# A change to a kernel

A Trainium2 kernel in Tile. Each change is traced through the code before it is run; then its result is given, and at the end why.

## The inputs

From the reference program:

~~~python
D_MODEL = 2048
BATCH = 1
SEQ = 256
DEPTH = 1
CHUNK = 64
Q_BLOCK = 128
FOX_HEADS = 8
FOX_HEAD_DIM = 128
FOX_WIDTH = FOX_HEADS * FOX_HEAD_DIM
CONV_WIDTH = 1024
CONV_K = 3
N_BRANCHES = 2
PLE_DIM = 256
N_GROUPS = 4
EXPERTS_PER_GROUP = 8
N_EXPERTS = N_GROUPS * EXPERTS_PER_GROUP
TOP_K_IN_GROUP = 2
EXPERT_FF = 512
NORM_EPS = 1e-6
IN_COLS = 3 * FOX_WIDTH + FOX_HEADS + 3 * CONV_WIDTH + N_BRANCHES * D_MODEL
kernel_name = "hybrid_fox_shortconv_hiermoe_block"
_drawn_inputs = setup_inputs
def setup_inputs(seed: int = 0) -> dict:
    key = jax.random.key(seed)
    ks = jax.random.split(key, 20)
    f32 = jnp.float32
    D, L = D_MODEL, DEPTH
    nrm = lambda k, shape, fan_in: jax.random.normal(k, shape, f32) * (fan_in ** -0.5)
    gain = lambda k, shape: 1.0 + 0.01 * jax.random.normal(k, shape, f32)
    return {
        "x": jax.random.normal(ks[0], (BATCH, SEQ, D), f32),
        "p": jax.random.normal(ks[1], (DEPTH, BATCH, SEQ, PLE_DIM), f32),
        "g_mix": gain(ks[2], (L, D)),
        "w_in": nrm(ks[3], (L, D, IN_COLS), D),
        "b_f": jax.random.uniform(ks[4], (L, FOX_HEADS), f32, 1.0, 4.0),
        "conv_w": nrm(ks[5], (L, CONV_K, CONV_WIDTH), CONV_K),
        "w_branch_a": nrm(ks[6], (L, FOX_WIDTH, D), FOX_WIDTH),
        "w_branch_b": nrm(ks[7], (L, CONV_WIDTH, D), CONV_WIDTH),
        "w_out": nrm(ks[8], (L, D, D), D),
        "g_ffn": gain(ks[9], (L, D)),
        "w_router_group": nrm(ks[10], (L, D, N_GROUPS), D),
        "b_router_group": 0.01 * jax.random.normal(ks[11], (L, N_GROUPS), f32),
        "w_router_expert": nrm(ks[12], (L, D, N_EXPERTS), D),
        "b_router_expert": 0.01 * jax.random.normal(ks[13], (L, N_EXPERTS), f32),
        "w_gate_up": nrm(ks[14], (L, N_EXPERTS, D, 2 * EXPERT_FF), D),
        "w_down": nrm(ks[15], (L, N_EXPERTS, EXPERT_FF, D), EXPERT_FF),
        "g_ple": gain(ks[16], (L, D)),
        "w_ple_gate": nrm(ks[17], (L, D, D), D),
        "w_ple_proj": nrm(ks[18], (L, PLE_DIM, D), PLE_DIM),
        "g_final": gain(ks[19], (D,)),
    }
def setup_inputs(seed=0):
    import zlib
    import numpy as np
    out = dict(_drawn_inputs(seed))
    spreads = {}
    factors = {'g_mix': 3.024,
     'g_ffn': 4.388,
     'b_router_group': 6.888,
     'b_router_expert': 8.0,
     'g_ple': 8.0,
     'g_final': 5.838}
    for name, (base, spread) in spreads.items():
        noise = np.random.default_rng([zlib.crc32(name.encode()), seed]).standard_normal(out[name].shape)
        drawn = base * np.exp(spread * noise) if base else spread * noise
        out[name] = __import__('jax').numpy.asarray(drawn.astype(out[name].dtype))
    for name, factor in factors.items():
        out[name] = (out[name] * factor).astype(out[name].dtype)
    return out
~~~

## The kernel

This version passes the check below. Parts that the changes do not touch are left out, as marked.

~~~python
from contextlib import ExitStack
import concourse.bass as bass
import concourse.tile as tile
from concourse import mybir
from concourse._compat import with_exitstack
F32 = mybir.dt.float32
FR = mybir.dt.float32r
BF = mybir.dt.bfloat16
I32 = mybir.dt.int32
U32 = mybir.dt.uint32
AF = mybir.ActivationFunctionType
OP = mybir.AluOpType
AX = mybir.AxisListType
P = 128
T = 256
NT = 2
D = 2048
KD = D // P
H = 8
FW = 1024
CW = 1024
NG = 4
EPG = 8
NE = 32
FF = 512
PD = 256
CAP = 32
EPS = 1e-6
BIG = 1024.0
NEG = -1.0e30
LOOK = 3
@with_exitstack
def block_kernel(
    ctx: ExitStack,
    tc: tile.TileContext,
    x, p, g_mix, w_in, b_f, conv_w, w_branch_a, w_branch_b, w_out, g_ffn,
    w_router_group, b_router_group, w_router_expert, b_router_expert,
    w_gate_up, w_down, g_ple, w_ple_gate, w_ple_proj, g_final, out,
):
    nc = tc.nc
    V, S, G, PE, SY = nc.vector, nc.scalar, nc.gpsimd, nc.tensor, nc.sync
    const = ctx.enter_context(tc.tile_pool(name="const", bufs=1))
    small = ctx.enter_context(tc.tile_pool(name="small", bufs=2))
    blocks = ctx.enter_context(tc.tile_pool(name="blocks", bufs=1))
    ev = ctx.enter_context(tc.tile_pool(name="ev", bufs=2))
    psum = ctx.enter_context(tc.tile_pool(name="psum", bufs=4, space=bass.MemoryType.PSUM))
    ctx.enter_context(tc.manual_schedule())
    uid = [0]
    def nm(s):
        uid[0] += 1
        return f"{s}_{uid[0]}"
    def acc():
        return psum.tile([P, 512], F32, name=nm("acc"), tag="acc")
    def tmp():
        return psum.tile([P, 512], F32, name=nm("tmp"), tag="tmp")
    def blk(b, shape, dt=F32):
        return blocks.tile(shape, dt, name=nm(f"b{b}"), tag=f"b{b}")
    xs = [blk(21 + t, [P, D]) for t in range(NT)]
    xr = x.rearrange("o (t p) d -> p (o t) d", p=P)
    def load_x(c):
        for t in range(NT):
            SY.dma_start(out=xs[t][:, c * 512:(c + 1) * 512], in_=xr[:, t, c * 512:(c + 1) * 512])
    load_x(0)
    jp = const.tile([P, P], I32, name="jp")
    G.iota(jp, pattern=[[1, P]], base=0, channel_multiplier=-1)
    ident = const.tile([P, P], F32, name="ident")
    V.tensor_scalar(ident, jp, 0.0, None, op0=OP.is_equal)
    gp = const.tile([72, P], F32, name="gp")
    S.dma_start(out=gp[0:16, :], in_=g_mix.rearrange("o (c p) -> (o c) p", p=P))
    S.dma_start(out=gp[16:32, :], in_=g_ffn.rearrange("o (c p) -> (o c) p", p=P))
    S.dma_start(out=gp[32:48, :], in_=g_ple.rearrange("o (c p) -> (o c) p", p=P))
    S.dma_start(out=gp[48:72, :], in_=conv_w.rearrange("o j (c p) -> (o j c) p", p=P))
    bfb = const.tile([P, H], F32, name="bfb")
    rb = const.tile([P, NG + NE], F32, name="rb")
    wr = const.tile([P, KD, NG + NE], F32, name="wr")
    pTt = const.tile([P, 2, T], F32, name="pTt")
    gps = tmp()
    PE.transpose(gps[:, 0:72], gp, ident[0:72, 0:72])
    gc = const.tile([P, 72], F32, name="gc")
    V.tensor_copy(gc, gps[:, 0:72])
    tri = const.tile([P, P], F32, name="tri")
    V.tensor_scalar(tri, jp, 0.0, None, op0=OP.is_ge)
    ones = const.tile([P, P], F32, name="ones")
    V.memset(ones, 1.0)
    ntri = const.tile([P, T], F32, name="ntri")
    V.tensor_scalar(ntri[:, 0:P], jp, 0.0, -1.0, op0=OP.is_ge, op1=OP.mult)
    V.memset(ntri[:, P:T], -1.0)
    mask = const.tile([P, P], F32, name="mask")
    V.tensor_scalar(mask, jp, 0.0, NEG, op0=OP.is_gt, op1=OP.mult)
    strib = const.tile([P, P], BF, name="strib")
    V.tensor_scalar(strib, jp, 0.0, None, op0=OP.is_gt)
    onesb = const.tile([P, P], BF, name="onesb")
    V.memset(onesb, 1.0)
    iof = const.tile([P, NE], F32, name="iof")
    G.iota(iof, pattern=[[1, NE]], base=0, channel_multiplier=0, allow_small_or_imprecise_dtypes=True)
    iob = const.tile([P, CAP], F32, name="iob")
    V.tensor_scalar(iob, iof[:, 0:CAP], -BIG, None, op0=OP.add)
    LG = const.tile([P, NT, 8], F32, name="LG")
    V.memset(LG, NEG)
    def rms(dst, parts):
        n = parts.shape[-1]
        ms = small.tile([P, NT], F32, name=nm("ms"), tag="ms")
        V.reduce_sum(ms, parts, axis=AX.X)
        V.tensor_scalar(ms, ms, 1.0 / D, EPS, op0=OP.mult, op1=OP.add)
        sq = small.tile([P, NT], F32, name=nm("sq"), tag="sq")
        S.activation(sq, ms, AF.Sqrt)
        V.reciprocal(dst, sq)
        t1 = small.tile([P, NT], F32, name=nm("t1"), tag="t1")
        V.tensor_mul(t1, dst, dst)
        V.tensor_mul(t1, t1, ms)
        V.tensor_scalar(t1, t1, -0.5, 1.5, op0=OP.mult, op1=OP.add)
        V.tensor_mul(dst, dst, t1)
    def split(h, l, src, scale=None):
        if scale is None:
            S.activation(h, src, AF.Copy)
            V.tensor_sub(l, src, h.bitcast(F32))
        else:
            S.activation(h, src, AF.Copy, scale=scale)
            V.scalar_tensor_tensor(l, src, scale, h.bitcast(F32), op0=OP.mult, op1=OP.subtract)
    fillers = []
    def pump(n=1):
        while n > 0 and fillers:
            try:
                next(fillers[0])
                n -= 1
            except StopIteration:
                fillers.pop(0)
    def drain():
        while fillers:
            pump()
    def rotate(lst):
        lst.append(lst.pop(0))
        return lst[-1]
    EARLY = [2, 3, 8, 9, 10, 11, 12, 13]
    free = EARLY + [18, 19, 20, 14, 15, 16, 17, 6, 7, 0, 1]
    def rot_blk(shape):
        return blk(rotate(free), shape)
    def retire(*bs):
        for b in bs:
            free.remove(b)
    class Experts:
        def __init__(self, alloc):
            self.alloc = alloc
            self.q = []
            self.n = 0
        def load_to(self, n):
            while self.n < min(n, 12 * NE):
                e, c = divmod(self.n, 12)
                if c < 8:
                    wt = self.alloc([P, 2, 2 * FF])
                    SY.dma_start(out=wt, in_=w_gate_up[0, e, 2 * c * P:(2 * c + 2) * P, :].rearrange(
                        "(k p) n -> p k n", p=P))
                else:
                    wt = self.alloc([P, D])
                    SY.dma_start(out=wt, in_=w_down[0, e, (c - 8) * P:(c - 7) * P, :])
                self.q.append(wt)
                self.n += 1
        def get(self, n):
            self.load_to(n + 1)
            return self.q.pop(0)
    ex1 = Experts(rot_blk)
    class Gemm:
        def __init__(self, spool, load):
            self.sp = spool
            self.load = load
            self.halves = []
            self.ns = 0
            self.nl = 0
            self.i = 0
            self.cur = {}
        def add(self, src, col, n, ks, acts, evac, before=None):
            cell = {}
            for k in range(0, ks, 2):
                self.halves.append((src, col, n, ks, k, acts, evac, before, cell))
        def load_to(self, j):
            while self.nl < min(j, len(self.halves)):
                src, col, n, ks, k, acts, evac, before, cell = self.halves[self.nl]
                if k % 4 == 0:
                    w = self.load([P, 4, n])
                    SY.dma_start(out=w, in_=src[0, k * P:(k + 4) * P, col:col + n].rearrange(
                        "(k p) n -> p k n", p=P))
                    cell[k] = w
                self.nl += 1
        def split_to(self, j):
            self.load_to(j)
            while self.ns < min(j, len(self.halves)):
                src, col, n, ks, k, acts, evac, before, cell = self.halves[self.ns]
                w = cell[k - k % 4]
                sb = self.sp([P, 2, 2, n])
                split(sb[:, 0], sb[:, 1], w[:, k % 4:k % 4 + 2, :])
                self.cur[self.ns] = sb
                self.ns += 1
        def run(self, upto=None, per=1):
            end = len(self.halves) if upto is None else upto
            while self.i < end:
                i = self.i
                src, col, n, ks, k, acts, evac, before, cell = self.halves[i]
                self.split_to(i + 1)
                if k == 0:
                    if before:
                        before()
                    cell["ps"] = [acc() for _ in range(NT)]
                self.split_to(i + 1 + LOOK)
                sb = self.cur.pop(i)
                for kk in range(2):
                    for t in range(NT):
                        ah, al = acts(k + kk, t)
                        o = cell["ps"][t][:, 0:n]
                        PE.matmul(o, ah, sb[:, 0, kk, :], start=(k + kk == 0), stop=False)
                        PE.matmul(o, ah, sb[:, 1, kk, :], start=False, stop=False)
                        PE.matmul(o, al, sb[:, 0, kk, :], start=False, stop=(k + kk == ks - 1))
                if k + 2 == ks:
                    evac(cell["ps"])
                self.i += 1
                if ks == KD and src is w_out and self.i % 3 == 0:
                    ex1.load_to(min(ex1.n + 1, len(EARLY)))
                pump(per)
    def pairs(h, l):
        return lambda k, t: (h[:, k, t * P:(t + 1) * P], l[:, k, t * P:(t + 1) * P])
    HT_H, HT_L = (0, 1), (2, 3)
    MG = ((4, 5), (6, 7))
    RING = [18, 19, 20]
    SPLIT = [14, 15, 16, 17]
    def ring(shape):
        return blk(rotate(RING), shape)
    def sblk(shape):
        return blk(rotate(SPLIT), shape, FR)
    r1 = const.tile([P, NT], F32, name="r1")
    rq = const.tile([P, NT], F32, name="rq")
    r2 = const.tile([P, NT], F32, name="r2")
    ss1 = const.tile([P, NT, 4], F32, name="ss1")
    ss2 = const.tile([P, NT, 4], F32, name="ss2")
    rps = None
    if True:
        hTh = [blk(b, [P, 8, T], FR) for b in HT_H]
        hTl = [blk(b, [P, 8, T], FR) for b in HT_L]
        def hact(k, t):
            sl = slice(t * P, (t + 1) * P)
            return hTh[k // 8][:, k % 8, sl], hTl[k // 8][:, k % 8, sl]
        g = Gemm(sblk, ring)
        def make_h(c4):
            for c in range(4 * c4, 4 * c4 + 4, 2):
                pv = tmp().rearrange("p (c t) -> p c t", c=2)
                for cc in range(2):
                    for t in range(NT):
                        PE.transpose(pv[:, cc, t * P:(t + 1) * P], xs[t][:, (c + cc) * P:(c + cc + 1) * P], ident)
                for cc in range(2):
                    split(hTh[c // 8][:, c % 8 + cc, :], hTl[c // 8][:, c % 8 + cc, :], pv[:, cc, :], gc[:, c + cc:c + cc + 1])
        qT = blk(4, [P, H, T])
        kT = blk(5, [P, H, T])
        vs = blk(6, [P, NT, FW])
        fs = small.tile([P, NT, H], F32, name="fs", tag="fs", bufs=1)
        ath = blk(8, [P, H, T], FR)
        atl = blk(9, [P, H, T], FR)
        bmh = blk(10, [P, H, T], FR)
        bml = blk(11, [P, H, T], FR)
        def norm1():
            for t in range(NT):
                for c in range(4):
                    jk = ev.tile([P, 512], F32, name=nm("jk"), tag="lg")
                    S.activation(jk, xs[t][:, c * 512:(c + 1) * 512], AF.Square, accum_out=ss1[:, t, c:c + 1])
                    if c % 2:
                        yield
            rms(r1, ss1)
            V.tensor_scalar(rq, r1, float(P) ** -0.5, None, op0=OP.mult)
            yield
        def late_loads():
            G.dma_start(out=bfb, in_=b_f.broadcast_to([P, H]))
            G.dma_start(out=rb[:, 0:NG], in_=b_router_group.broadcast_to([P, NG]))
            G.dma_start(out=rb[:, NG:], in_=b_router_expert.broadcast_to([P, NE]))
            G.dma_start(out=wr[:, :, 0:NG], in_=w_router_group.rearrange("o (k p) c -> p (o k) c", p=P))
            G.dma_start(out=wr[:, :, NG:], in_=w_router_expert.rearrange("o (k p) c -> p (o k) c", p=P))
            G.dma_start(out=psb, in_=p.rearrange("l o (t p) c -> p (l o t) c", p=P))
            yield
            for t in range(NT):
                pt = tmp()
                for c in range(2):
                    PE.transpose(pt[:, c * P:(c + 1) * P], psb[:, t, c * P:(c + 1) * P], ident)
                V.tensor_copy(pTt[:, :, t * P:(t + 1) * P], pt[:, 0:2 * P].rearrange("p (c t) -> p c t", c=2))
                yield
        psb = blk(13, [P, NT, PD])
        fillers.append(norm1())
        fillers.append(late_loads())
        def scaled(dst, ps, r, n=512):
            S.activation(dst[:, 0, :], ps[0][:, 0:n], AF.Copy, scale=r[:, 0:1])
            V.tensor_scalar(dst[:, 1, :], ps[1][:, 0:n], r[:, 1:2], None, op0=OP.mult)
        def qk_evac(dst, j, r):
            def f(ps):
                sbt = blk(12, [P, NT, 512])
                scaled(sbt, ps, r)
                def gen():
                    yield
                    for t in range(NT):
                        pt = tmp().rearrange("p (h t) -> p h t", h=4)
                        for h in range(4):
                            PE.transpose(pt[:, h, :], sbt[:, t, h * P:(h + 1) * P], ident)
                        V.tensor_copy(dst[:, 4 * j:4 * j + 4, t * P:(t + 1) * P], pt)
                        yield
                fillers.append(gen())
            return f
        for j in range(2):
            g.add(w_in, j * 512, 512, KD, hact, qk_evac(qT, j, rq))
        for j in range(2):
            g.add(w_in, FW + j * 512, 512, KD, hact, qk_evac(kT, j, r1))
        def attention():
            z = fs
            ab = small.tile([P, NT, H], F32, name="ab", tag="ab", bufs=1)
            S.activation(ab, z, AF.Abs)
            S.activation(ab, ab, AF.Exp, scale=-1.0)
            S.activation(ab, ab, AF.Ln, bias=1.0)
            lf = small.tile([P, NT, H], F32, name="lf", tag="lf", bufs=1)
            V.scalar_tensor_tensor(lf, z, 0.0, ab, op0=OP.min, op1=OP.subtract)
            yield
            cp = tmp()
            PE.matmul(cp[:, 0:H], tri, lf[:, 0, :], start=True, stop=True)
            PE.matmul(cp[:, H:2 * H], ones, lf[:, 0, :], start=True, stop=False)
            PE.matmul(cp[:, H:2 * H], tri, lf[:, 1, :], start=False, stop=True)
            cs = small.tile([P, NT, H], F32, name="cs", tag="cs", bufs=1)
            V.tensor_copy(cs, cp[:, 0:2 * H].rearrange("p (t h) -> p t h", t=NT))
            yield
            ncB = blk(7, [P, H, T])
            mb = mask[:, None, :].to_broadcast([P, 2, P])
            for h2 in range(0, H, 2):
                pn = tmp().rearrange("p (h t) -> p h t", h=2)
                for h in range(2):
                    PE.matmul(pn[:, h, :], lf[:, 0, h2 + h:h2 + h + 1].to_broadcast([P, P]), ntri,
                              start=True, stop=False)
                    PE.matmul(pn[:, h, P:T], lf[:, 1, h2 + h:h2 + h + 1].to_broadcast([P, P]), ntri[:, 0:P],
                              start=False, stop=True)
                S.activation(ncB[:, h2:h2 + 2, 0:P], pn[:, :, 0:P], AF.Copy)
                V.tensor_add(ncB[:, h2:h2 + 2, P:T], pn[:, :, P:T], mb)
                yield
            def logits(h):
                pl = tmp()
                PE.matmul(pl[:, 0:P], qT[:, h, 0:P], kT[:, h, 0:P], start=True, stop=True)
                PE.matmul(pl[:, P:P + T], qT[:, h, P:T], kT[:, h, :], start=True, stop=True)
                lg = ev.tile([P, 384], F32, name=nm("lg"), tag="lg")
                V.scalar_tensor_tensor(lg[:, 0:P], pl[:, 0:P], cs[:, 0, h:h + 1], ncB[:, h, 0:P],
                                       op0=OP.add, op1=OP.add)
                V.tensor_add(lg[:, 0:P], lg[:, 0:P], mask)
                V.scalar_tensor_tensor(lg[:, P:384], pl[:, P:384], cs[:, 1, h:h + 1], ncB[:, h, :],
                                       op0=OP.add, op1=OP.add)
                m = small.tile([P, 4], F32, name=nm("m"), tag="m")
                V.reduce_max(m[:, 0:1], lg[:, 0:P], axis=AX.X, negate=True)
                V.reduce_max(m[:, 1:2], lg[:, P:384], axis=AX.X, negate=True)
                S.activation(lg[:, 0:P], lg[:, 0:P], AF.Exp, bias=m[:, 0:1], accum_out=m[:, 2:3])
                S.activation(lg[:, P:384], lg[:, P:384], AF.Exp, bias=m[:, 1:2], accum_out=m[:, 3:4])
                V.reciprocal(m[:, 2:4], m[:, 2:4])
                V.tensor_scalar(lg[:, 0:P], lg[:, 0:P], m[:, 2:3], None, op0=OP.mult)
                V.tensor_scalar(lg[:, P:384], lg[:, P:384], m[:, 3:4], None, op0=OP.mult)
                return lg
            def ptrans(lg):
                pt = tmp()
                for i in range(3):
                    PE.transpose(pt[:, i * P:(i + 1) * P], lg[:, i * P:(i + 1) * P], ident)
                ptb = ev.tile([P, 384], F32, name=nm("pt"), tag="pt")
                S.activation(ptb, pt[:, 0:384], AF.Copy)
                return ptb
            def pv(h, ptb):
                po = tmp()
                PE.matmul(po[:, 0:T], vs[:, 0, h * P:(h + 1) * P], ptb[:, 0:T], start=True, stop=False)
                PE.matmul(po[:, P:T], vs[:, 1, h * P:(h + 1) * P], ptb[:, T:384], start=False, stop=True)
                split(ath[:, h, :], atl[:, h, :], po[:, 0:T])
# ... lines 364 to 375 left out
            def f(ps):
                n = 344 if j < 2 else 336
                for t in range(NT):
                    o = vs[:, t, j * 344:j * 344 + n]
                    if t == 0:
                        S.activation(o, ps[t][:, 0:n], AF.Copy, scale=r1[:, t:t + 1])
                    else:
                        V.tensor_scalar(o, ps[t][:, 0:n], r1[:, t:t + 1], None, op0=OP.mult)
                    if j == 2:
                        V.scalar_tensor_tensor(fs[:, t, :], ps[t][:, n:344], r1[:, t:t + 1], bfb,
                                               op0=OP.mult, op1=OP.add)
                if j == 2:
                    fillers.append(attention())
# ... lines 389 to 394 left out
        GA = C0 + CW
        GB = GA + D
        conv = {}
        def u_evac(j):
            def f(ps):
                ub = blk(12, [P, 2, NT, 512])
                scaled(ub[:, 0], ps, r1)
                conv["u"] = ub
            return f
        def cg_evac(j):
            def f(ps):
                us = conv["u"][:, 0]
                for t in range(NT):
                    V.scalar_tensor_tensor(us[:, t, :], ps[t], r1[:, t:t + 1], us[:, t, :],
                                           op0=OP.mult, op1=OP.mult)
                zy = blk(13, [P, 2, 4, T])
                zT, yT = zy[:, 0], zy[:, 1]
                conv["y"] = yT
                def gen():
                    yield
                    for t in range(NT):
                        pt = tmp().rearrange("p (h t) -> p h t", h=4)
                        for h in range(4):
                            PE.transpose(pt[:, h, :], us[:, t, h * P:(h + 1) * P], ident)
                        S.activation(zT[:, :, t * P:(t + 1) * P], pt, AF.Copy)
                        yield
                    for c in range(4):
                        w = [gc[:, 48 + 8 * k + 4 * j + c:49 + 8 * k + 4 * j + c] for k in range(3)]
                        V.tensor_scalar(yT[:, c, :], zT[:, c, :], w[2], None, op0=OP.mult)
                        V.scalar_tensor_tensor(yT[:, c, 1:T], zT[:, c, 0:T - 1], w[1], yT[:, c, 1:T],
                                               op0=OP.mult, op1=OP.add)
                        V.scalar_tensor_tensor(yT[:, c, 2:T], zT[:, c, 0:T - 2], w[0], yT[:, c, 2:T],
                                               op0=OP.mult, op1=OP.add)
                        if c % 2:
                            yield
                fillers.insert(0, gen())
            return f
        def bg_evac(j):
            def f(ps):
                sbt = conv["u"][:, 1]
                scaled(sbt, ps, r1)
                yT = conv["y"]
                def gen():
                    yield
                    for t in range(NT):
                        pt = tmp().rearrange("p (h t) -> p h t", h=4)
                        for h in range(4):
                            PE.transpose(pt[:, h, :], sbt[:, t, h * P:(h + 1) * P], ident)
                        sl = slice(t * P, (t + 1) * P)
                        V.tensor_mul(yT[:, :, sl], pt, yT[:, :, sl])
                        split(bmh[:, 4 * j:4 * j + 4, sl], bml[:, 4 * j:4 * j + 4, sl], yT[:, :, sl])
                        yield
                fillers.insert(0, gen())
# ... lines 448 to 454 left out
        def gate_evac(which):
            def f(ps):
                if which == "a":
                    sig["t"] = blk(12, [P, 2, NT, 512])
                sg = sig["t"][:, "ab".index(which)]
                for t in range(NT):
                    S.activation(sg[:, t, :], ps[t], AF.Sigmoid, scale=r1[:, t:t + 1])
                sig[which] = sg
            return f
        def a_evac(ps):
            sg = sig["a"]
            for t in range(NT):
                V.tensor_mul(sg[:, t, :], ps[t], sg[:, t, :])
        def b_evac(n):
            def f(ps):
                sa, sb_ = sig["a"], sig["b"]
                for t in range(NT):
                    V.tensor_mul(sb_[:, t, :], ps[t], sb_[:, t, :])
                    V.tensor_add(sa[:, t, :], sa[:, t, :], sb_[:, t, :])
                def gen():
                    yield
                    for t in range(NT):
                        pt = tmp().rearrange("p (h t) -> p h t", h=4)
                        for h in range(4):
                            PE.transpose(pt[:, h, :], sa[:, t, h * P:(h + 1) * P], ident)
                        mh, ml = merged[n // 2]
                        c0 = 4 * (n % 2)
                        split(mh[:, c0:c0 + 4, t * P:(t + 1) * P], ml[:, c0:c0 + 4, t * P:(t + 1) * P], pt)
                        yield
                fillers.insert(0, gen())
            return f
        def alloc_merged():
            drain()
            for i, bb in enumerate(MG):
                merged[i] = tuple(blk(b, [P, H, T], FR) for b in bb)
        aact = pairs(ath, atl)
        bact = pairs(bmh, bml)
        for n in range(4):
            g.add(w_in, GA + n * 512, 512, KD, hact, gate_evac("a"))
            g.add(w_in, GB + n * 512, 512, KD, hact, gate_evac("b"))
            g.add(w_branch_a, n * 512, 512, H, aact, a_evac, alloc_merged if n == 0 else None)
            g.add(w_branch_b, n * 512, 512, H, bact, b_evac(n))
        def mact(k, t):
            mh, ml = merged[k // 8]
            return mh[:, k % 8, t * P:(t + 1) * P], ml[:, k % 8, t * P:(t + 1) * P]
        x1g = {}
        def o_evac(n):
            def f(ps):
                sl = slice(n * 512, (n + 1) * 512)
                for t in range(NT):
                    V.tensor_add(xs[t][:, sl], ps[t], xs[t][:, sl])
                for t in range(NT):
                    jk = ev.tile([P, 512], F32, name=nm("jk"), tag="lg")
                    S.activation(jk, xs[t][:, sl], AF.Square, accum_out=ss2[:, t, n:n + 1])
                def gen():
                    nonlocal rps
                    if n == 0:
                        rps = tmp()
                    if n % 2 == 0:
                        x1g["t"] = blk(n // 2, [P, 8, T])
                    xg_ = x1g["t"][:, 4 * (n % 2):4 * (n % 2) + 4, :]
                    if n < 3:
                        yield
                    for t in range(NT):
                        pt = tmp().rearrange("p (h t) -> p h t", h=4)
                        for h in range(4):
                            PE.transpose(pt[:, h, :], xs[t][:, (4 * n + h) * P:(4 * n + h + 1) * P], ident)
                        V.tensor_mul(xg_[:, :, t * P:(t + 1) * P], pt,
                                     gc[:, 16 + 4 * n:20 + 4 * n].unsqueeze(2).to_broadcast([P, 4, P]))
                        yield
                    for h in range(4):
                        k = 4 * n + h
                        PE.matmul(rps[0:NG + NE, 0:T], wr[:, k, :], xg_[:, h, :], start=(k == 0), stop=(k == KD - 1))
                        if h % 2:
                            yield
                fillers.append(gen())
            return f
        for n in range(4):
            g.add(w_out, n * 512, 512, KD, mact, o_evac(n), drain if n == 0 else None)
        for c in range(4):
            g.load_to(2 * c + 1)
            if c < 3:
                load_x(c + 1)
            make_h(c)
            g.split_to(c + 1)
        g.run()
        drain()
        rms(r2, ss2)
        lT = small.tile([NG + NE, T], F32, name="lT", tag="lT", bufs=1)
        V.tensor_copy(lT, rps[0:NG + NE, 0:T])
        pr = tmp()
        for t in range(NT):
            PE.transpose(pr[:, t * 36:(t + 1) * 36], lT[:, t * P:(t + 1) * P], ident[0:36, 0:36])
        LE = small.tile([P, NT, NE], F32, name="LE", tag="LE", bufs=1)
        for t in range(NT):
            V.scalar_tensor_tensor(LG[:, t, 0:NG], pr[:, t * 36:t * 36 + NG], r2[:, t:t + 1], rb[:, 0:NG],
                                   op0=OP.mult, op1=OP.add)
            V.scalar_tensor_tensor(LE[:, t, :], pr[:, t * 36 + NG:(t + 1) * 36], r2[:, t:t + 1], rb[:, NG:],
                                   op0=OP.mult, op1=OP.add)
    gm8 = small.tile([P, NT, 8], F32, name="gm8", tag="gm8", bufs=1)
    gi8 = small.tile([P, NT, 8], U32, name="gi8", tag="gi8", bufs=1)
    for t in range(NT):
        V.max(gm8[:, t, :], LG[:, t, :])
        V.max_index(gi8[:, t, :], gm8[:, t, :], LG[:, t, :])
    gif = small.tile([P, NT, 1], F32, name="gif", tag="gif", bufs=1)
    V.tensor_copy(gif, gi8[:, :, 0:1])
    pen = small.tile([P, NT, NG], F32, name="pen", tag="pen", bufs=1)
    V.tensor_tensor(pen, iof[:, None, 0:NG].to_broadcast([P, NT, NG]), gif.to_broadcast([P, NT, NG]),
                    op=OP.not_equal)
    V.tensor_scalar(pen, pen, NEG, None, op0=OP.mult)
# ... lines 565 to 567 left out
    v8 = small.tile([P, NT, 8], F32, name="v8", tag="v8", bufs=1)
    i8 = small.tile([P, NT, 8], U32, name="i8", tag="i8", bufs=1)
# ... lines 570 to 572 left out
    i2 = small.tile([P, NT, 2], F32, name="i2", tag="i2", bufs=1)
    V.tensor_copy(i2, i8[:, :, 0:2])
    M1 = small.tile([P, NT, NE], F32, name="M1", tag="M1", bufs=1)
    M2 = small.tile([P, NT, NE], F32, name="M2", tag="M2", bufs=1)
    Mb = small.tile([P, NT, NE], BF, name="Mb", tag="Mb", bufs=1)
# ... lines 578 to 585 left out
    pos = const.tile([P, NT, NE], F32, name="pos")
# ... lines 587 to 591 left out
    mx = small.tile([P, 1], F32, name="mx", tag="mx", bufs=1)
    V.reduce_max(mx, cn[:, 0:NE], axis=AX.X)
    ge = small.tile([P, 8], F32, name="ge", tag="ge", bufs=1)
    V.tensor_scalar(ge, iof[:, 0:8], float(CAP), mx[:, 0:1], op0=OP.mult, op1=OP.is_lt)
    nrf = small.tile([P, 1], F32, name="nrf", tag="nrf", bufs=1)
    V.reduce_sum(nrf, ge, axis=AX.X)
    nri = const.tile([P, 1], I32, name="nri")
    V.tensor_copy(nri, nrf)
    iob4 = iob[:, None, :].to_broadcast([P, 4, CAP])
    Wt = const.tile([P, NT, NE], F32, name="Wt")
    def weights():
        gm = small.tile([P, NT], F32, name="gm", tag="gm", bufs=1)
        V.tensor_scalar(gm, gm8[:, :, 0], -1.0, None, op0=OP.mult)
        vm = small.tile([P, NT], F32, name="vm", tag="vm", bufs=1)
        V.tensor_scalar(vm, v8[:, :, 0], -1.0, None, op0=OP.mult)
        sm = small.tile([P, NT, 2], F32, name="sm", tag="sm", bufs=1)
        eg = small.tile([P, NT, 8], F32, name="eg", tag="eg", bufs=1)
        ee = small.tile([P, NT, NE], F32, name="ee", tag="ee", bufs=1)
        pk = small.tile([P, NT, 2], F32, name="pk", tag="pk", bufs=1)
# ... lines 611 to 616 left out
        den = small.tile([P, NT, 1], F32, name="den", tag="den", bufs=1)
        V.reduce_sum(den, pk, axis=AX.X)
        V.reciprocal(den, den)
        V.tensor_tensor(pk, pk, sm[:, :, 0:1].to_broadcast([P, NT, 2]), op=OP.mult)
        V.tensor_tensor(pk, pk, den.to_broadcast([P, NT, 2]), op=OP.mult)
# ... lines 622 to 624 left out
    x2 = [None, None]
    def quad_sel(q):
        SS = ev.tile([P, 2, NT, 4, CAP], F32, name=nm("SS"), tag="lg")
        Sq, Sr = SS[:, 0], SS[:, 1]
        for t in range(NT):
            V.tensor_tensor(Sq[:, t], pos[:, t, 4 * q:4 * q + 4].unsqueeze(2).to_broadcast([P, 4, CAP]), iob4,
                            op=OP.is_equal)
            V.tensor_scalar(Sr[:, t], Sq[:, t], r2[:, t:t + 1], None, op0=OP.mult)
        return Sq, Sr
    def gather(xg, Sr, c4):
        ps = tmp().rearrange("p (c s) -> p c s", c=4)
        for c in range(4):
            k = 4 * c4 + c
            for t in range(NT):
                PE.matmul(ps[:, c, :], xs[t][:, k * P:(k + 1) * P], Sr[:, t].rearrange("p e s -> p (e s)"),
                          start=(t == 0), stop=(t == 1))
        V.tensor_mul(xg[:, 4 * c4:4 * c4 + 4, :], ps,
                     gc[:, 16 + 4 * c4:20 + 4 * c4].unsqueeze(2).to_broadcast([P, 4, P]))
    def quad_wsel(Sq, q):
        SwT = small.tile([P, T], F32, name=nm("SwT"), tag="SwT", bufs=1)
        ps = tmp()
        for t in range(NT):
            Sw = small.tile([P, 4, CAP], F32, name=nm("Sw"), tag="Sw", bufs=1)
            V.tensor_tensor(Sw, Sq[:, t], Wt[:, t, 4 * q:4 * q + 4].unsqueeze(2).to_broadcast([P, 4, CAP]),
                            op=OP.mult)
            PE.transpose(ps[:, t * P:(t + 1) * P], Sw.rearrange("p e s -> p (e s)"), ident)
        V.tensor_copy(SwT, ps[:, 0:T])
        return SwT
    def gate_up(e, i, xg, c, gu, ex):
        wt = ex.get(12 * e + c)
        for kk in range(2):
            k = 2 * c + kk
            wv = wt[:, kk, :].rearrange("p (a b) -> p a b", a=2)
            for j in range(4):
                PE.matmul(gu[32 * j:32 * j + 32, 0:2 * P], xg[:, k, CAP * i:CAP * i + CAP],
                          wv[:, :, P * j:P * j + P], start=(k == 0), stop=(k == KD - 1), tile_position=(0, 32 * j))
    def hidden(gu):
        hh = ev.tile([P, 2, P], F32, name=nm("hh"), tag="pt")
        sg, hT = hh[:, 0], hh[:, 1]
        S.activation(sg, gu[:, 0:P], AF.Sigmoid)
        V.tensor_mul(sg, gu[:, 0:P], sg)
        V.tensor_mul(sg, gu[:, P:2 * P], sg)
        ph = tmp()
        PE.transpose(ph[:, 0:P], sg, ident)
        S.activation(hT, ph[:, 0:P], AF.Copy)
        return hT
    def down(e, i, hT, y4, ex):
        py = acc()
        for f in range(4):
            wt = ex.get(12 * e + 8 + f)
            for c in range(4):
                PE.matmul(py[32 * c:32 * c + 32, :], hT[:, 32 * f:32 * f + 32], wt[:, 512 * c:512 * c + 512],
                          start=(f == 0), stop=(f == 3), tile_position=(0, 32 * c))
        for c in range(4):
            o = y4[CAP * i:CAP * i + CAP, 512 * c:512 * c + 512]
            if c % 2 == 0:
                S.activation(o, py[32 * c:32 * c + 32, :], AF.Copy)
            else:
                V.tensor_copy(o, py[32 * c:32 * c + 32, :])
    def combine(SwT, y4, base):
        for c in range(4):
            sl = slice(512 * c, 512 * c + 512)
            for t in range(NT):
                ps = acc()
                PE.matmul(ps, SwT[:, t * P:(t + 1) * P], y4[:, sl], start=True, stop=True)
                V.tensor_add(x2[t][:, sl], ps, base[t][:, sl])
    ss3 = const.tile([P, NT, 4], F32, name="ss3")
    ss4 = const.tile([P, NT, 4], F32, name="ss4")
    r3 = const.tile([P, NT], F32, name="r3")
    r4 = const.tile([P, NT], F32, name="r4")
    ppl = []
    def ple_proj():
        ws = []
        for c in range(2):
            wt = rot_blk([P, D])
            SY.dma_start(out=wt, in_=w_ple_proj[0, c * P:(c + 1) * P, :])
            ws.append(wt)
        for t in range(NT):
            ppl.append(blk(12 + t, [P, D]))
            for n in range(4):
                ps = acc()
                for c in range(2):
                    PE.matmul(ps, pTt[:, c, t * P:(t + 1) * P], ws[c][:, 512 * n:512 * n + 512],
                              start=(c == 0), stop=(c == 1))
                S.activation(ppl[t][:, 512 * n:512 * n + 512], ps, AF.Copy)
    def experts(ex, first):
        for q in range(8):
# ... lines 712 to 715 left out
            for i in range(4):
# ... lines 717 to 729 left out
                hT = hidden(gu)
                if first and q == 0 and i == 0:
                    weights()
                if i == 0:
                    SwT = quad_wsel(Sq, q)
                if first and q == 7 and i == 1:
                    ple_proj()
                down(e, i, hT, y4, ex)
            if first and q == 0:
                x2[:] = [blk(t, [P, D]) for t in range(NT)]
                combine(SwT, y4, xs)
            else:
                combine(SwT, y4, x2)
    experts(ex1, True)
    gfb = blk(6, [P, D])
    S.dma_start(out=gfb, in_=g_final.rearrange("(o d) -> o d", o=1).broadcast_to([P, D]))
    xT = {}
    def xact(k, t):
        xh, xl = xT[k // 8]
        return xh[:, k % 8, t * P:(t + 1) * P], xl[:, k % 8, t * P:(t + 1) * P]
    PG = [2, 3, 8, 9, 10, 11, 7]
    g2 = Gemm(sblk, lambda sh: blk(rotate(PG), sh))
    def p_evac(n):
        def f(ps):
            sl = slice(512 * n, 512 * n + 512)
            for t in range(NT):
                sg = ev.tile([P, 512], F32, name=nm("sgp"), tag="lg")
                S.activation(sg, ps[t], AF.Sigmoid, scale=r3[:, t:t + 1])
                V.tensor_mul(sg, sg, ppl[t][:, sl])
                V.tensor_add(x2[t][:, sl], x2[t][:, sl], sg)
                S.activation(sg, x2[t][:, sl], AF.Square, accum_out=ss4[:, t, n:n + 1])
        return f
    for n in range(4):
        g2.add(w_ple_gate, n * 512, 512, KD, xact, p_evac(n))
    g2.load_to(2 * len(PG))
    g2.split_to(LOOK + 1)
    nr = nc.values_load(nri[0:1, 0:1], min_val=1, max_val=8)
    with tc.For_i(1, nr, 1):
        V.tensor_scalar(pos, pos, -float(CAP), None, op0=OP.add)
        experts(Experts(ring), False)
    PG += RING
    for i in range(2):
        xT[i] = (blk(4 + i, [P, 8, T], FR), blk(21 + i, [P, 8, T], FR))
    def ple_in(c4):
        for t in range(NT):
            sl = slice(c4 * 512, (c4 + 1) * 512)
            jk = ev.tile([P, 512], F32, name=nm("jk"), tag="lg")
            S.activation(jk, x2[t][:, sl], AF.Square, accum_out=ss3[:, t, c4:c4 + 1])
        for c in range(4 * c4, 4 * c4 + 4, 2):
            pv = tmp().rearrange("p (c t) -> p c t", c=2)
            for cc in range(2):
                for t in range(NT):
                    PE.transpose(pv[:, cc, t * P:(t + 1) * P], x2[t][:, (c + cc) * P:(c + cc + 1) * P], ident)
            for cc in range(2):
                xh, xl = xT[(c + cc) // 8]
                split(xh[:, (c + cc) % 8, :], xl[:, (c + cc) % 8, :], pv[:, cc, :], gc[:, 32 + c + cc:33 + c + cc])
    for c4 in range(4):
        ple_in(c4)
    rms(r3, ss3)
    g2.run()
    rms(r4, ss4)
    orr = out.rearrange("o (t p) d -> p (o t) d", p=P)
    for t in range(NT):
        for h in range(2):
            sl = slice(h * 1024, (h + 1) * 1024)
            V.scalar_tensor_tensor(x2[t][:, sl], x2[t][:, sl], r4[:, t:t + 1], gfb[:, sl], op0=OP.mult, op1=OP.mult)
            SY.dma_start(out=orr[:, t, sl], in_=x2[t][:, sl])
_INS = ["x", "p", "g_mix", "w_in", "b_f", "conv_w", "w_branch_a", "w_branch_b", "w_out", "g_ffn",
        "w_router_group", "b_router_group", "w_router_expert", "b_router_expert",
        "w_gate_up", "w_down", "g_ple", "w_ple_gate", "w_ple_proj", "g_final"]
def kernel(**inputs):
    import numpy as _np
# ... lines 802 to 804 left out
    from concourse.bass_utils import run_bass_kernel_spmd as _run
    nc = _bacc.Bacc("TRN2", target_bir_lowering=False, num_devices=1)
    arrays, args = {}, []
    for name in _INS:
        a = _np.ascontiguousarray(inputs[name])
        arrays[f"in_{name}_dram"] = a
        args.append(nc.dram_tensor(f"in_{name}_dram", a.shape, _mybir.dt.from_np(a.dtype), kind="ExternalInput").ap())
    args.append(nc.dram_tensor("out_0_dram", (1, T, D), _mybir.dt.float32, kind="ExternalOutput").ap())
# ... lines 813 to 817 left out
~~~

## The check

Each version is built for the chip and then run in the instruction-level simulator with its race detector on. The run must end, and the outputs must be finite and agree with the reference within bounds. A version can fail by a data race, a semaphore race, a deadlock, NaN or inf, wrong values, a read of memory that it has not written, or a refusal by the build. The simulator fills memory that was never written with NaN and refuses most reads of bytes that still belong to an earlier tile. Tile gives a tile its slot at its first write; tiles of one tag take their slots in the order in which the code first writes them, while other ready work may be reordered; a deadlock over slots is found when the kernel is built. The race detector takes semaphore waits and drains, with what follows from them, as order. Queue order serves between TensorE's matmuls and transposes, except in the row-tile case below; on another engine it does not order a compute instruction's write after an earlier compute instruction's read, whatever the distance. It also counts as data races, when nothing orders them, two engines on one PSUM bank and 32-partition quadrant, reads included; two matmuls from different row tiles of one tiling mode into one bank and quadrant; and two Pool instructions in which different Q7 cores both read or both write the same 16 partitions, the cores being counted from each operand's start partition. A wait on an engine's compute instruction covers its earlier compute instructions. Most reads of SBUF or PSUM bytes last written under another tensor's name are refused, padding included.

## Change 1, to the kernel above

~~~diff
--- before.py
+++ after.py
@@ -43,6 +43,7 @@
     small = ctx.enter_context(tc.tile_pool(name="small", bufs=2))
     blocks = ctx.enter_context(tc.tile_pool(name="blocks", bufs=1))
     ev = ctx.enter_context(tc.tile_pool(name="ev", bufs=2))
+    dram = ctx.enter_context(tc.tile_pool(name="dram", bufs=1, space=bass.MemoryType.DRAM))
     psum = ctx.enter_context(tc.tile_pool(name="psum", bufs=4, space=bass.MemoryType.PSUM))
     ctx.enter_context(tc.manual_schedule())
     uid = [0]
@@ -60,16 +61,16 @@
     def load_x(c):
         for t in range(NT):
             SY.dma_start(out=xs[t][:, c * 512:(c + 1) * 512], in_=xr[:, t, c * 512:(c + 1) * 512])
+    gp = const.tile([72, P], F32, name="gp")
+    SY.dma_start(out=gp[0:16, :], in_=g_mix.rearrange("o (c p) -> (o c) p", p=P))
+    S.dma_start(out=gp[16:32, :], in_=g_ffn.rearrange("o (c p) -> (o c) p", p=P))
+    S.dma_start(out=gp[32:48, :], in_=g_ple.rearrange("o (c p) -> (o c) p", p=P))
+    S.dma_start(out=gp[48:72, :], in_=conv_w.rearrange("o j (c p) -> (o j c) p", p=P))
     load_x(0)
     jp = const.tile([P, P], I32, name="jp")
     G.iota(jp, pattern=[[1, P]], base=0, channel_multiplier=-1)
     ident = const.tile([P, P], F32, name="ident")
     V.tensor_scalar(ident, jp, 0.0, None, op0=OP.is_equal)
-    gp = const.tile([72, P], F32, name="gp")
-    S.dma_start(out=gp[0:16, :], in_=g_mix.rearrange("o (c p) -> (o c) p", p=P))
-    S.dma_start(out=gp[16:32, :], in_=g_ffn.rearrange("o (c p) -> (o c) p", p=P))
-    S.dma_start(out=gp[32:48, :], in_=g_ple.rearrange("o (c p) -> (o c) p", p=P))
-    S.dma_start(out=gp[48:72, :], in_=conv_w.rearrange("o j (c p) -> (o j c) p", p=P))
     bfb = const.tile([P, H], F32, name="bfb")
     rb = const.tile([P, NG + NE], F32, name="rb")
     wr = const.tile([P, KD, NG + NE], F32, name="wr")
@@ -131,8 +132,8 @@
     def rotate(lst):
         lst.append(lst.pop(0))
         return lst[-1]
-    EARLY = [2, 3, 8, 9, 10, 11, 12, 13]
-    free = EARLY + [18, 19, 20, 14, 15, 16, 17, 6, 7, 0, 1]
+    EARLY = [1, 2, 3, 8, 9, 10, 11, 12, 13, 20]
+    free = EARLY + [18, 19, 14, 15, 16, 17, 6, 7, 0]
     def rot_blk(shape):
         return blk(rotate(free), shape)
     def retire(*bs):
@@ -212,7 +213,9 @@
                 if k + 2 == ks:
                     evac(cell["ps"])
                 self.i += 1
-                if ks == KD and src is w_out and self.i % 3 == 0:
+                if src is w_out and 20 in RING and self.nl >= len(self.halves) - 26:
+                    RING.remove(20)
+                if src is w_out and self.i % 3 == 0:
                     ex1.load_to(min(ex1.n + 1, len(EARLY)))
                 pump(per)
     def pairs(h, l):
@@ -265,12 +268,14 @@
             V.tensor_scalar(rq, r1, float(P) ** -0.5, None, op0=OP.mult)
             yield
         def late_loads():
-            G.dma_start(out=bfb, in_=b_f.broadcast_to([P, H]))
-            G.dma_start(out=rb[:, 0:NG], in_=b_router_group.broadcast_to([P, NG]))
-            G.dma_start(out=rb[:, NG:], in_=b_router_expert.broadcast_to([P, NE]))
-            G.dma_start(out=wr[:, :, 0:NG], in_=w_router_group.rearrange("o (k p) c -> p (o k) c", p=P))
-            G.dma_start(out=wr[:, :, NG:], in_=w_router_expert.rearrange("o (k p) c -> p (o k) c", p=P))
-            G.dma_start(out=psb, in_=p.rearrange("l o (t p) c -> p (l o t) c", p=P))
+            for _ in range(6):
+                yield
+            SY.dma_start(out=bfb, in_=b_f.broadcast_to([P, H]))
+            SY.dma_start(out=rb[:, 0:NG], in_=b_router_group.broadcast_to([P, NG]))
+            SY.dma_start(out=rb[:, NG:], in_=b_router_expert.broadcast_to([P, NE]))
+            SY.dma_start(out=wr[:, :, 0:NG], in_=w_router_group.rearrange("o (k p) c -> p (o k) c", p=P))
+            SY.dma_start(out=wr[:, :, NG:], in_=w_router_expert.rearrange("o (k p) c -> p (o k) c", p=P))
+            SY.dma_start(out=psb, in_=p.rearrange("l o (t p) c -> p (l o t) c", p=P))
             yield
             for t in range(NT):
                 pt = tmp()
@@ -305,8 +310,11 @@
         def attention():
             z = fs
             ab = small.tile([P, NT, H], F32, name="ab", tag="ab", bufs=1)
-            S.activation(ab, z, AF.Abs)
+            V.tensor_scalar(ab, z, -1.0, None, op0=OP.mult)
+            V.tensor_tensor(ab, ab, z, op=OP.max)
+            yield
             S.activation(ab, ab, AF.Exp, scale=-1.0)
+            yield
             S.activation(ab, ab, AF.Ln, bias=1.0)
             lf = small.tile([P, NT, H], F32, name="lf", tag="lf", bufs=1)
             V.scalar_tensor_tensor(lf, z, 0.0, ab, op0=OP.min, op1=OP.subtract)
@@ -319,16 +327,20 @@
             V.tensor_copy(cs, cp[:, 0:2 * H].rearrange("p (t h) -> p t h", t=NT))
             yield
             ncB = blk(7, [P, H, T])
-            mb = mask[:, None, :].to_broadcast([P, 2, P])
-            for h2 in range(0, H, 2):
-                pn = tmp().rearrange("p (h t) -> p h t", h=2)
-                for h in range(2):
-                    PE.matmul(pn[:, h, :], lf[:, 0, h2 + h:h2 + h + 1].to_broadcast([P, P]), ntri,
-                              start=True, stop=False)
-                    PE.matmul(pn[:, h, P:T], lf[:, 1, h2 + h:h2 + h + 1].to_broadcast([P, P]), ntri[:, 0:P],
-                              start=False, stop=True)
-                S.activation(ncB[:, h2:h2 + 2, 0:P], pn[:, :, 0:P], AF.Copy)
-                V.tensor_add(ncB[:, h2:h2 + 2, P:T], pn[:, :, P:T], mb)
+            crow = dram.tile([H, T], F32, name="crow")
+            ct = tmp()
+            PE.matmul(ct[0:H, 0:T], lf[:, 0, :], ntri, start=True, stop=False)
+            PE.matmul(ct[0:H, P:T], lf[:, 1, :], ntri[:, 0:P], start=False, stop=True)
+            cts = small.tile([H, T], F32, name="cts", tag="cts", bufs=1)
+            V.tensor_copy(cts, ct[0:H, 0:T])
+            SY.dma_start(out=crow, in_=cts)
+            SY.dma_start(out=ncB, in_=crow.rearrange("h t -> (h t)").rearrange("(o n) -> o n", o=1).broadcast_to(
+                [P, H * T]).rearrange("p (h t) -> p h t", h=H))
+            for _ in range(4):
+                yield
+            for h4 in range(0, H, 4):
+                V.tensor_add(ncB[:, h4:h4 + 4, P:T], ncB[:, h4:h4 + 4, P:T],
+                             mask[:, None, :].to_broadcast([P, 4, P]))
                 yield
             def logits(h):
                 pl = tmp()
@@ -510,9 +522,8 @@
                     nonlocal rps
                     if n == 0:
                         rps = tmp()
-                    if n % 2 == 0:
-                        x1g["t"] = blk(n // 2, [P, 8, T])
-                    xg_ = x1g["t"][:, 4 * (n % 2):4 * (n % 2) + 4, :]
+                        x1g["t"] = blk(0, [P, 2, 4, T])
+                    xg_ = x1g["t"][:, n % 2]
                     if n < 3:
                         yield
                     for t in range(NT):
@@ -530,13 +541,14 @@
                 fillers.append(gen())
             return f
         for n in range(4):
-            g.add(w_out, n * 512, 512, KD, mact, o_evac(n), drain if n == 0 else None)
+            g.add(w_out, n * 512, 512, KD, mact, o_evac(n))
         for c in range(4):
             g.load_to(2 * c + 1)
             if c < 3:
                 load_x(c + 1)
             make_h(c)
-            g.split_to(c + 1)
+            if c:
+                g.run(2 * c)
         g.run()
         drain()
         rms(r2, ss2)
@@ -669,18 +681,18 @@
         S.activation(hT, ph[:, 0:P], AF.Copy)
         return hT
     def down(e, i, hT, y4, ex):
-        py = acc()
+        py = [acc(), acc()]
         for f in range(4):
             wt = ex.get(12 * e + 8 + f)
             for c in range(4):
-                PE.matmul(py[32 * c:32 * c + 32, :], hT[:, 32 * f:32 * f + 32], wt[:, 512 * c:512 * c + 512],
+                PE.matmul(py[c % 2][32 * c:32 * c + 32, :], hT[:, 32 * f:32 * f + 32], wt[:, 512 * c:512 * c + 512],
                           start=(f == 0), stop=(f == 3), tile_position=(0, 32 * c))
         for c in range(4):
             o = y4[CAP * i:CAP * i + CAP, 512 * c:512 * c + 512]
             if c % 2 == 0:
-                S.activation(o, py[32 * c:32 * c + 32, :], AF.Copy)
+                S.activation(o, py[0][32 * c:32 * c + 32, :], AF.Copy)
             else:
-                V.tensor_copy(o, py[32 * c:32 * c + 32, :])
+                V.tensor_copy(o, py[1][32 * c:32 * c + 32, :])
     def combine(SwT, y4, base):
         for c in range(4):
             sl = slice(512 * c, 512 * c + 512)
@@ -751,17 +763,27 @@
     g2 = Gemm(sblk, lambda sh: blk(rotate(PG), sh))
     def p_evac(n):
         def f(ps):
+            if n == 0:
+                drain()
             sl = slice(512 * n, 512 * n + 512)
+            sgs = []
             for t in range(NT):
                 sg = ev.tile([P, 512], F32, name=nm("sgp"), tag="lg")
                 S.activation(sg, ps[t], AF.Sigmoid, scale=r3[:, t:t + 1])
-                V.tensor_mul(sg, sg, ppl[t][:, sl])
-                V.tensor_add(x2[t][:, sl], x2[t][:, sl], sg)
-                S.activation(sg, x2[t][:, sl], AF.Square, accum_out=ss4[:, t, n:n + 1])
+                sgs.append(sg)
+            if n == 3:
+                dum = small.tile([P, 1], F32, name="dum", tag="dum", bufs=1)
+                S.activation(dum, ss3[:, 0, 0:1], AF.Sqrt)
+            for t in range(NT):
+                V.tensor_mul(sgs[t], sgs[t], ppl[t][:, sl])
+                V.tensor_add(x2[t][:, sl], x2[t][:, sl], sgs[t])
+                S.activation(sgs[t], x2[t][:, sl], AF.Square, accum_out=ss4[:, t, n:n + 1])
+            for t in range(NT):
+                V.tensor_mul(x2[t][:, sl], x2[t][:, sl], gfb[:, sl])
         return f
     for n in range(4):
         g2.add(w_ple_gate, n * 512, 512, KD, xact, p_evac(n))
-    g2.load_to(2 * len(PG))
+    g2.load_to(8)
     g2.split_to(LOOK + 1)
     nr = nc.values_load(nri[0:1, 0:1], min_val=1, max_val=8)
     with tc.For_i(1, nr, 1):
@@ -771,10 +793,6 @@
     for i in range(2):
         xT[i] = (blk(4 + i, [P, 8, T], FR), blk(21 + i, [P, 8, T], FR))
     def ple_in(c4):
-        for t in range(NT):
-            sl = slice(c4 * 512, (c4 + 1) * 512)
-            jk = ev.tile([P, 512], F32, name=nm("jk"), tag="lg")
-            S.activation(jk, x2[t][:, sl], AF.Square, accum_out=ss3[:, t, c4:c4 + 1])
         for c in range(4 * c4, 4 * c4 + 4, 2):
             pv = tmp().rearrange("p (c t) -> p c t", c=2)
             for cc in range(2):
@@ -783,16 +801,30 @@
             for cc in range(2):
                 xh, xl = xT[(c + cc) // 8]
                 split(xh[:, (c + cc) % 8, :], xl[:, (c + cc) % 8, :], pv[:, cc, :], gc[:, 32 + c + cc:33 + c + cc])
+    def norm3():
+        for c4 in range(4):
+            for t in range(NT):
+                sl = slice(c4 * 512, (c4 + 1) * 512)
+                jk = ev.tile([P, 512], F32, name=nm("jk"), tag="lg")
+                S.activation(jk, x2[t][:, sl], AF.Square, accum_out=ss3[:, t, c4:c4 + 1])
+                yield
+        rms(r3, ss3)
+        yield
+    fillers.append(norm3())
     for c4 in range(4):
         ple_in(c4)
-    rms(r3, ss3)
+        if c4:
+            g2.run(2 * c4, 2 if c4 < 3 else 1)
     g2.run()
     rms(r4, ss4)
     orr = out.rearrange("o (t p) d -> p (o t) d", p=P)
-    for t in range(NT):
-        for h in range(2):
-            sl = slice(h * 1024, (h + 1) * 1024)
-            V.scalar_tensor_tensor(x2[t][:, sl], x2[t][:, sl], r4[:, t:t + 1], gfb[:, sl], op0=OP.mult, op1=OP.mult)
+    for h in range(4):
+        for t in range(NT):
+            sl = slice(h * 512, (h + 1) * 512)
+            if t == 0:
+                S.activation(x2[t][:, sl], x2[t][:, sl], AF.Copy, scale=r4[:, t:t + 1])
+            else:
+                V.tensor_scalar(x2[t][:, sl], x2[t][:, sl], r4[:, t:t + 1], None, op0=OP.mult)
             SY.dma_start(out=orr[:, t, sl], in_=x2[t][:, sl])
 _INS = ["x", "p", "g_mix", "w_in", "b_f", "conv_w", "w_branch_a", "w_branch_b", "w_out", "g_ffn",
         "w_router_group", "b_router_group", "w_router_expert", "b_router_expert",
~~~

### Trace

1. The hunks, in order.
- A DRAM pool `dram`, bufs=1, is added.
- The `gp` loads move ahead of `load_x(0)`; rows 0:16 go by SY.
- `EARLY` becomes ten blocks, with 1 and 20; `free` is reordered.
- `Gemm.run` removes 20 from `RING` during w_out; the early expert loads go up to ten.
- `late_loads` yields six times first, then loads `bfb`, `rb`, `wr`, `psb` through SY.
- `attention`: Abs becomes mult and max on V; `ncB` is filled through DRAM `crow` [8,256] and a broadcast DMA.
- `o_evac`: `x1g` is one tile of tag b0, [P,2,4,T].
- w_out loses its `drain`; the opening loop calls `g.run(2 * c)` instead of `g.split_to(c + 1)`.
- `down`: two `acc` banks for `py`.
- `p_evac`: drain at n=0, reordered math, `gfb` multiply, `dum`; `g2.load_to(8)`.
- `ple_in` loses its squares, which become the filler `norm3`; `g2.run` is interleaved.
- The output is scaled on S or V in 512-column pieces.

2. `gp`. Four DMAs write rows 0:16, 16:32, 32:48, 48:72; `PE.transpose(gps[:, 0:72], gp, ...)` reads all 72. The writers stay ahead of the reader, under the same tile. Closed.

3. Early loads and tags. Halves before w_out: q and k 4×8=32, three v pieces 24, six conv pieces 48 (taking two of each of u, cg, bg, whose `add` lines are partly left out), gates and branches 4×(8+8+4+4)=96, so 200; w_out is halves 200 to 231. `self.i % 3 == 0` holds at 201, 204, ..., 231, eleven times, enough for ten loads. Load 1 takes block 1, formerly `hTh[1]`, whose last reader is a w_in half before 200. Load 8, at 222, takes block 12, whose last reader is the generator of `b_evac(3)`; that generator ends by about half 202. Load 10 takes block 20. `20 in RING and self.nl >= len(self.halves) - 26` becomes true once nl reaches 206, and later ring loads use 18 and 19; the splits of the old tile in 20 are written a few halves later, long before load 10. No reader is left behind a new tile on these tags.

4. Does removing `drain` before w_out leave `merged` incomplete? `b_evac(3)` runs in half 199 and does `fillers.insert(0, gen())`. The pump of 199 runs to the first yield, 200 writes t=0, 201 writes t=1. Those are merged k=12..15, first read at half 206. The writes precede the reads.

5. The opening loop, run by hand:
```
for c in range(4):
    g.load_to(2 * c + 1)
    if c < 3: load_x(c + 1)
    make_h(c)
    if c: g.run(2 * c)
```
c=0: `load_x(1)`, `make_h(0)`, no run. Columns 0:1024 of `xs` have writers. c=1: `load_x(2)` brings columns 1024:1536, `make_h(1)` makes k=4..7, then `g.run(2)`. Halves 0 and 1 use k=0..3, made by `make_h(0)`; by the end of `split_to(5)` three tiles are loaded, at halves 0, 2, 4, into three ring slots. The operands of the matmuls are in place.

6. What does the pump at the end of each half emit now? `run(upto, per=1)` ends every half with `pump(per)`. The first filler is `norm1`, appended before `late_loads`; its body has no opening yield. It runs `for t`, `for c`, a Square on `xs[t][:, c * 512:(c + 1) * 512]`, and `if c % 2: yield`.
- Half 0's pump: t=0, c=0 and 1, columns 0:1024. Written by `load_x(0)` and `load_x(1)`.
- Half 1's pump: t=0, c=2, columns 1024:1536, written by `load_x(2)`; then c=3, columns 1536:2048.

Who writes columns 1536:2048 before that? Only `load_x(3)`, which is called when the outer c is 2, after `g.run(2)` has returned. `xs[0]` is the first tile of tag b21, so no earlier data are there either. In the former code `g.run()` came only after all four loads, and no half was pumped within the loop.

7. Could ordering by Tile close this? Tile tracks dependencies from the order in which instructions are traced. The ACT Square is traced before the DMA of `load_x(3)`, so the DMA is made to wait for the read as a write after a read. That is no race, but it fixes the wrong order: the Square always reads 512 columns per partition that nothing has written. `S.activation(jk, xs[0][:, 1536:2048], AF.Square, accum_out=ss1[:, 0, 3:4])` therefore meets the NaN fill. If the run went on, `ss1` would feed `rms(r1, ss1)` and NaN would spread to q, k and v.

The following steps of `norm1`, t=1, are pumped at c=2 (run to half 4), after `load_x(3)`, and are sound. So exactly one read is bad.

8. `rq` for `qk_evac` at half 7: `norm1` takes five pumps, so `rms` is written by half 4's pump. `late_loads` then starts. That order is in place.

9. `attention` with DRAM: `crow` is written from `cts` and read back by a second SY DMA. The Trainium skill says DMAs on one queue are not ordered, so a completion wait is needed; `crow` is a pool tile, so the dependency is tracked. `ct[0:H, 0:T]` with `start=True` covers the bank columns before the accumulate on P:T. The `attention` body is partly left out.

10. `x1g`: n=0 and n=2 share half 0 of one tile, and the rewrite is tracked against the router matmuls; `blk(0)` replaces `hTh[0]`, no longer read by then.

11. `down`: c=0,2 write quadrants 0 and 2 of one bank, read by ACT; c=1,3 write quadrants 1 and 3 of the other, read by DVE. ACT and DVE no longer share a bank there. `experts` is partly left out; its retire and prefetch lines are not guessed.

12. Tail: the pump of half 4 puts `rms(r3, ss3)` before the first Sigmoid that uses `r3`, at half 7, and `norm3` reads `x2` before it is changed. `gfb` is loaded before `g2` runs. `rms(r4, ss4)` uses sums taken before the `gfb` multiply, and r4 and gfb commute up to rounding. `g2.run(2)` at c4=1 needs k=0..3, present.

13. Weighing: the one fault found is certain on every schedule and comes near the start: the second pump inside `g.run(2)` at c=1 squares `xs[0][:, 1536:2048]` before `load_x(3)` is even written in the code. It is a read of never-written memory; NaN is its consequence and the nearest alternative label. The forecast is that the run stops on that read.

Verdict before the run: it reads memory that it has not written, or goes out of bounds (chance of passing: 4 in 100).

### Result

The version read memory that it had not written, or went out of bounds.

~~~text
RuntimeError: Attempt to read data for sbuf tensor b21_1_74 (id: 6) accessed memory that's uninitialized
~~~

## Trying a fix

Step 6 found it. The message's `b21_1` is `xs[0]`, tag b21 with counter 1; its unwritten bytes are columns 1536:2048, squared by the second pump. Their DMA has to be traced before `g.run(2)`, so the load moves and the pump count stays.

~~~diff
--- before.py
+++ after.py
@@ -545,6 +545,8 @@
         for c in range(4):
             g.load_to(2 * c + 1)
-            if c < 3:
+            if c < 2:
                 load_x(c + 1)
+            if c == 1:
+                load_x(c + 2)
             make_h(c)
             if c:
~~~

All four column groups of both `xs` tiles get their writers by c=1, before any pump, each exactly once. No tile or slot is added, and the fillers keep their positions. The main risk is a fault the early stop hid: the six new yields put the transposes of the first `sbt` after half 15 writes the next b12 tile, though the build accepted that order. The `crow` round trip and the tail are also untested. Chance of passing: 76 in 100.

The patched version passed the check.

The run confirms that the missing writer of `xs[0]` was the fault and, though not on a chip, that the patched version passes whole. The patch cures it: `load_x(3)` now comes before the first pump, with no added wait. It gives up only the later place of that load, which now stands on SY ahead of the weight load for half 4. The `sbt` order that the forecast feared raised no error, but no hunk is proven alone.

## Why change 1 failed

The deciding rule is in the check's text: a version can fail by a read of memory that it has not written, and most such reads are refused, the Square's here among them. Tile's dependencies follow the order of the code, so a DMA traced later can only wait for the read.

The passing kernel has the same `norm1`, but its loop called `g.split_to(c + 1)` and never `g.run`, so no filler was pumped there.

On a chip the result would be wrong too: the code makes `ss1[:, 0, 3:4]` from leftover bytes, which gives a wrong `r1` for the first 128 tokens (not run).

The trace in hindsight. Steps 6 and 7 decided it, and they hold.

One detail of step 3 is off: `split_to` loads and splits up to the same half, so when `nl` reaches 206 the splits of the tile in block 20 are already written, not written a few halves later. Its conclusion stands.

The counts 24 and 48 in step 3 rest on partly left-out `g.add` lines, and steps 9 and 11 touch bodies partly left out. The first error stopped the run before it could test steps 8 to 12. The patched version leaves those parts as they were and passes, which supports their conclusions together, though not each reason. The trace named no second fault, and none showed.

To carry over. When a change runs a loop that also pumps queued generators before all inputs are loaded, list every read in each pumped step and check that its load is issued earlier in the code, not only the operands of the matmuls.
